# A change to a kernel

A Trainium2 kernel in raw Bass. Each change is traced through the code before it is run; then its result is given, and at the end why.

## The inputs

From the reference program:

~~~python
D_MODEL = 1024
BATCH = 1
SEQ = 512
DEPTH = 2
SSM_GROUP = 16
N_GROUPS = D_MODEL // SSM_GROUP
SSM_STATE = 64
N_HEADS = 16
HEAD_DIM = D_MODEL // N_HEADS
ATTN_DIM = N_HEADS * HEAD_DIM
D_FF = 4 * D_MODEL
Q_BLOCK = 128
N_A_LAYERS = DEPTH // 2
N_B_LAYERS = DEPTH - N_A_LAYERS
RMS_EPS = 1e-6
DT_MIN = 1e-3
DT_MAX = 1e-1
DEPTH_2 = 1
MEM_LEN = 256
DIFF_HEADS = 8
DIFF_HEAD_DIM = 64
DIFF_V_DIM = 2 * DIFF_HEAD_DIM
DIFF_QK_WIDTH = DIFF_HEADS * 2 * DIFF_HEAD_DIM
DIFF_WIDTH = DIFF_HEADS * DIFF_V_DIM
CONV_WIDTH = D_MODEL
CONV_K = 3
MEM_HEADS = 4
MEM_HEAD_DIM = 256
MEM_WIDTH = MEM_HEADS * MEM_HEAD_DIM
N_BRANCH = 3
D_FF_2 = 4 * D_MODEL
NORM_EPS = 1e-6
MASK_VALUE = -1e30
SPLIT_SIZES = (DIFF_QK_WIDTH, DIFF_QK_WIDTH, DIFF_WIDTH, 3 * CONV_WIDTH, MEM_WIDTH, N_BRANCH * D_MODEL)
SPLIT_POINTS = tuple(int(v) for v in np.cumsum(SPLIT_SIZES)[:-1])
PROJ_WIDTH = int(sum(SPLIT_SIZES))
_drawn_inputs = setup_inputs
def setup_inputs(seed=0):
    out = dict(first_inputs(seed))
    for name, value in second_inputs(seed + 1).items():
        if name != "x":
            out[name + "_2"] = value
    return out
def setup_inputs(seed=0):
    import zlib
    import numpy as np
    out = dict(_drawn_inputs(seed))
    spreads = {}
    factors = {'ssm_a_re': 64.0,
     'norm_mem_g_2': 8.0,
     'q_norm_g_2': 6.577,
     'k_norm_g_2': 6.163,
     'lam_k1_2': 2.997,
     'lam_q2_2': 24.141,
     'lam_k2_2': 64.0,
     'subln_g_2': 11.855,
     'mq_norm_g_2': 8.0,
     'mk_norm_g_2': 8.0,
     'norm_mlp_g_2': 3.802}
    for name, (base, spread) in spreads.items():
        noise = np.random.default_rng([zlib.crc32(name.encode()), seed]).standard_normal(out[name].shape)
        drawn = base * np.exp(spread * noise) if base else spread * noise
        out[name] = __import__('jax').numpy.asarray(drawn.astype(out[name].dtype))
    for name, factor in factors.items():
        out[name] = (out[name] * factor).astype(out[name].dtype)
    return out
~~~

## The kernel

This version passes the check below. Parts that the changes do not touch are left out, as marked.

~~~python
import math
from contextlib import ExitStack
import numpy as np
import concourse.bass as bass
from concourse import mybir
F32 = mybir.dt.float32
F32R = mybir.dt.float32r
ACT = mybir.ActivationFunctionType
ALU = mybir.AluOpType
AX = mybir.AxisListType
P = 128
D = 1024
L = 512
KC = D // P
# ... lines 15 to 17 left out
EPS = 1e-6
G = 64
GC = 16
NS = 64
CH = P // GC
NK = L // CH
GB = 8
BATCHES = G // GB
SB = 16
SI = NK // SB
ZP = 4
# ... lines 29 to 31 left out
DH = 8
MH = 4
ML = 256
MB = ML // P
# ... lines 36 to 44 left out
FIRST, COUNT, NSLAB = {}, dict(STAGES), 0
for _n, _c in STAGES:
    FIRST[_n] = NSLAB
    NSLAB += _c
RAW = 4
MEM_SLABS, MEM_PAIRS, MEM_ROWS = 16, 8, 4
VECS = ["mlp0", "mix1", "kv", "mlp1", "final", "mix_2", "memg", "mlp_2", "cw0", "cw1", "cw2", "bg0", "bg1", "bg2"]
# ... lines 52 to 55 left out
class Slab:
    def __init__(self, at, idx, it, body):
        self.at, self.idx, self.it, self.body = at, idx, it, body
    def done(self, d=0):
        n = self.at + d + 1
        return n if self.it is None else self.it * self.body + n
    def raw_full(self, d=0):
        n = 16 * ((self.at + d) // RAW + 1)
        return n if self.it is None else self.it * (16 * self.body // RAW) + n
    def chunk(self, per=1):
        n = self.idx // per
        return n if self.it is None else self.it * (self.body // per) + n
class Counts:
    def __init__(self):
        self.n, self.it, self.per = {}, None, {}
    def up(self, sem, by=1):
        self.n[sem] = self.n.get(sem, 0) + by
        return self.now(sem)
    def now(self, sem, d=0):
        n = self.n.get(sem, 0) + d
        return n if self.it is None or not self.per.get(sem) else self.it * self.per[sem] + n
def loop(eng, cnt, times, per):
    before = {s: cnt.n.get(s, 0) for s in per}
    with eng.Fori(0, times) as it:
        cnt.it, cnt.per = it, per
        yield it
        cnt.it, cnt.per = None, {}
# ... lines 83 to 85 left out
def slabs(eng, cnt, name, per, body=4, peel=0):
    first, count = FIRST[name], COUNT[name]
    if first + count == NSLAB:
        peel = count // body
    for s in range(min(peel * body, count)):
        yield Slab(first + s, s, None, 0)
    turns = count // body - peel
    if count % body or turns < 2:
        for s in range(peel * body, count):
            yield Slab(first + s, s, None, 0)
        return
    for it in loop(eng, cnt, turns, per):
        for s in range(body):
            yield Slab(first + peel * body + s, peel * body + s, it, body)
def two_blocks(nc, a):
    ctx = ExitStack()
    base = 16512
    KB = 1024
    def at(name, off, shape, dt=F32):
# ... lines 105 to 111 left out
    XH, XL = at("x_hi", P1 * KB, [KC, L], F32R), at("x_lo", (P1 + 16) * KB, [KC, L], F32R)
    AH, AL = at("a_hi", P2 * KB, [KC, L], F32R), at("a_lo", (P2 + 16) * KB, [KC, L], F32R)
    QH, QL = at("q_hi", P3 * KB, [KC, L], F32R), at("q_lo", (P3 + 16) * KB, [KC, L], F32R)
    KH, KL = at("k_hi", P4 * KB, [KC, L], F32R), at("k_lo", (P4 + 16) * KB, [KC, L], F32R)
    VH2, VL2 = at("v2_hi", P2 * KB, [TB, D], F32R), at("v2_lo", (P2 + 16) * KB, [TB, D], F32R)
# ... lines 117 to 131 left out
    MX = at("mem_x", P2 * KB, [KC, ML])
    KR, VR = at("mem_k_raw", (P2 + 8) * KB, [KC, ML]), at("mem_v_raw", (P2 + 16) * KB, [MB, D])
# ... lines 134 to 143 left out
    U = ss("ssm_u", G * NK * 4, [G, NK])
    V = ss("ssm_v", G * NK * 4, [G, NK])
# ... lines 146 to 148 left out
    Cre, Cim, B0, DK = (at(n, i * G * GC * 4, [G, GC]) for i, n in enumerate(("c_re", "c_im", "b_0", "d_diag")))
    CL = ss("ssm_cl", G * CH * GC * 4, [G, CH, GC])
    Y = ss("ssm_y", G * NK * 4, [G, NK])
    USQ = at("ssm_usq", so - 3 * G * NK * 4, [G, NK])
    ME, MST = at("mem_early", so - 8 * KB, [KC, ML]), at("mem_stage", so - 16 * KB, [MEM_ROWS, 2 * ML])
# ... lines 154 to 156 left out
    KP = ss("ssm_kp", 2 * GB * (2 * CH - 1) * GC * 4, [2, GB, 2 * CH - 1, GC])
# ... lines 158 to 181 left out
    RB = sm("rms", [L])
    T, T2, SQ, ACC, PSQ = (sm(n, [L]) for n in ("t", "t2", "sq", "acc", "psq"))
    VAL = at("val", (P2 + 28) * KB, [L])
    ident = sm("ident", [P])
    onesd = sm("ones", [P])
# ... lines 187 to 189 left out
    VECT, COLT = sm("vecs", [len(VECS), KC]), sm("cols", [len(COLS)])
    vec = {n: VECT[:, i, :] for i, n in enumerate(VECS)}
# ... lines 192 to 203 left out
    SA = {}
# ... lines 205 to 210 left out
    with ctx:
        LIN = [pb("lin0"), pb("lin1")]
        SCP = ctx.enter_context(nc.psum_tensor("sc", [P, 2 * 512], F32))
        SC = [SCP[:, 0:512], SCP[:, 512:1024], pb("sc2")]
        CS = [SC[0][:, 0:P], SC[2][:, 0:2 * P], SC[0][:, P:L], SC[1][:]]
        BANKS = ((3,), (2, 0), (1,))
        TRP = ctx.enter_context(nc.psum_tensor("tr", [P, 2 * 512], F32))
        TR = [TRP[:, 0:512], TRP[:, 512:1024], pb("tr2")]
        AUX = TR[2]
# ... lines 220 to 223 left out
        for i, n in enumerate("fr fi var rms".split()):
            SA[n] = SC[2][:, i * G:(i + 1) * G]
# ... lines 226 to 232 stand in the diff
        s_raw = [sem(f"raw_full{i}") for i in range(RAW)]
        s_hi, s_lo = sem("w_hi_done"), sem("w_lo_done")
        s_used, s_evac = sem("slab_used"), sem("slab_evac")
        s_x, s_hid = sem("x_ready"), sem("hid_ready")
        s_t, s_h = sem("t_ready"), sem("h_ready")
        s_step, s_astep, s_pstep = sem("dve_step"), sem("act_step"), sem("pool_step")
        s_in = [sem(f"in{i}") for i in range(7)]
        s_out = sem("out_written")
        s_ss, s_ms, s_v, s_rt = sem("sumsq_ready"), sem("meansq_ready"), sem("var_ready"), sem("root_ready")
        s_sig, s_sq, s_tp = sem("sig_ready"), sem("square_ready"), sem("transposed")
# ... lines 243 to 247 left out
        s_ph, s_pl, s_o, s_oh = sem("probs_hi"), sem("probs_lo"), sem("attn_out"), sem("attn_hi")
        s_tab, s_b0, s_cl, s_wt, s_wtt, s_wi = (sem(n) for n in ("tables_ready", "b0_ready", "cl_ready", "wt_ready", "wt_transposed", "wi_ready"))
        s_k, s_kp, s_vk, s_vr, s_yk = (sem(n) for n in ("kernels_done", "kp_ready", "inflow_done", "inflow_read", "within_done"))
        s_mt = [sem(f"mt_full{i}") for i in range(2)]
        s_u, s_usq, s_usum = (sem(n) for n in ("u_ready", "u_squares", "u_sum"))
        s_pow, s_xt, s_kd = (sem(n) for n in ("powers_ready", "power_tables", "kp_d_added"))
        s_state, s_y2, s_z = (sem(n) for n in ("states_ready", "y2_done", "z_ready"))
        s_zd, s_zb = ([sem(f"{n}{i}") for i in range(ZP)] for n in ("z_dram", "zb_full"))
        s_mg = sem("merged_ready")
        s_memin = sem("mem_in")
        s_cols, s_me, s_mex = sem("cols_in"), sem("mem_early_in"), sem("mem_scaled")
        s_mw = [sem(f"mem_w{i}") for i in range(RAW)]
        s_mu, s_mread, s_mst, s_kvr = sem("mem_slab_used"), sem("mem_pair_read"), sem("mem_stored"), sem("mem_kv_raw_in")
# ... lines 261 to 267 left out
        def toeplitz_rows(eng, b, j):
            eng.dma_start(MT[j * GC:(j + 1) * GC, b % 2, :, :],
                          KP[0:GC, b % 2, :, j:j + CH, :].rearrange("p g j c -> p g (j c)")).then_inc(s_mt[b % 2], 16)
# ... lines 271 to 277 stand in the diff
                sp.dma_start(raw[:, slot, :], a["w"][bass.ds(slab, 1), :, :].rearrange("a p n -> (a p) n")).then_inc(full, 16)
            sp.dma_start(COLT[:], a["cols"]).then_inc(s_cols, 16)
            sp.wait_ge(s_in[0], 16)
            for dst, name in ((Bre, "b_re"), (Bim, "b_im")):
                sp.dma_start(dst[:], a[name]).then_inc(s_in[5], 16)
# ... lines 283 to 291 left out
            def mem_store(p):
                sp.wait_ge(s_mread, p + 1)
                sp.dma_start(a["kv"][p], mem_stage[p]).then_inc(s_mst, 16)
            def weights(s):
                sp.wait_ge(s_mu, MEM_SLABS - RAW + s + 1)
                load(s, s, s_raw[s])
            for i in range(RAW):
                mem_load(i)
            def mem_next(p):
# ... lines 301 to 321 stand in the diff
                             a["z"][h * D // ZP:(h + 1) * D // ZP].rearrange("(n p) t -> p n t", p=P)).then_inc(s_zb[h], 16)
            for h in range(ZP):
# ... lines 324 to 335 stand in the diff
                        sp.wait_ge(s_lo, it * RAW + (s + 1 - RAW))
                        load(s, it * RAW + s, s_raw[s])
# ... lines 338 to 347 left out
            first, last = (qkv0 + 6) // RAW * RAW, -(-(qkv0 + 30) // RAW) * RAW
# ... lines 349 to 364 left out
        def _(pe):
            c = Counts()
            def linear(sl, xh, xl, cols=L, mid=None, ready=None, mid_at=3):
                b = (sl.at) % 2
                pe.wait_ge(s_lo, sl.done())
                if sl.at >= 2:
                    pe.wait_ge(s_evac, sl.done(-2))
                out = LIN[b][:, 0:cols]
                for k in range(KC):
                    if ready is not None:
                        pe.wait_ge(s_x, ready(k))
                    if k == mid_at and mid is not None:
                        mid()
                    w = slice(k * P, (k + 1) * P)
                    nc.tensor.matmul(out, WH[:, b, w], xh[:, k, 0:cols], start=(k == 0), stop=False)
                    nc.tensor.matmul(out, WH[:, b, w], xl[:, k, 0:cols], start=False, stop=False)
                    last = nc.tensor.matmul(out, WL[:, b, w], xh[:, k, 0:cols], start=False, stop=(k == KC - 1))
                last.then_inc(s_used, 1)
# ... lines 383 to 389 left out
            def stage(name, xh, xl, cols=L, ready=None, norm=False, mid=None, mid_at=3):
                first = ready is not None
                second = None
                for sl in slabs(pe, c, name, {}, peel=int(first)):
# ... lines 394 to 398 left out
                    first = False
            mem_at = [0]
            def memory(n):
                for i in range(mem_at[0], mem_at[0] + n):
                    slab, k = divmod(i, KC)
                    pair, half = divmod(slab, 2)
                    bank = MB_OF[pair]
# ... lines 406 to 422 left out
            for h in range(2):
                pe.wait_ge(s_usq, h + 1)
                for b in range(h * BATCHES // 2, (h + 1) * BATCHES // 2):
                    last = nc.tensor.matmul(AUX[:], bo16, USQ[:, b * GB:(b + 1) * GB, :].rearrange("p g k -> p (g k)"),
                                            start=(b == 0), stop=(b == BATCHES - 1))
            last.then_inc(s_usum, 1)
# ... lines 429 to 435 stand in the diff
                if b == 0:
                    pe.wait_ge(s_mread, 2)
# ... lines 438 to 448 left out
                                            start=True, stop=True)
                last.then_inc(s_vk, 1)
# ... lines 451 to 459 stand in the diff
                if b:
                    pe.wait_ge(s_kp, 2 * b)
# ... lines 462 to 464 left out
                                            CL[:, at_g, :, :].rearrange("p j c -> p (j c)"), start=True, stop=True)
                last.then_inc(s_k, 1)
# ... lines 467 to 481 stand in the diff
                        pe.wait_ge(s_state, part)
                for g in range(GB):
                    at_g = b * GB + g
                    last = nc.tensor.matmul(WB[b][:, g * NK:(g + 1) * NK], CL[:, at_g, :, :].rearrange("p j c -> p (j c)"),
                                            S[:, at_g, :], start=False, stop=(g == GB - 1))
                last.then_inc(s_y2, 1)
            kernels(0)
# ... lines 489 to 508 stand in the diff
                pe.wait_ge(s_lo, sl.done())
                for k in chunks_of:
                    pe.wait_ge(s_x, z_ready(k))
                    w = slice(k * P, (k + 1) * P)
                    nc.tensor.matmul(LIN[sl.idx][:], WH[:, sl.idx, w], QH[:, k, :], start=(k == 0), stop=False)
                    nc.tensor.matmul(LIN[sl.idx][:], WH[:, sl.idx, w], QL[:, k, :], start=False, stop=False)
# ... lines 515 to 526 stand in the diff
            def mlp(name):
                ready = chunks()
                hid0 = c.now(s_hid)
                buf = [(AH, AL), (QH, QL)]
                for part in ("up0", "up1", "down0", "up2", "down1", "up3", "down2", "down3"):
                    q = int(part[-1])
                    if part[:-1] == "up":
                        stage(f"{name}.{part}", XH, XL, L, ready, True)
                        ready = None
# ... lines 536 to 540 left out
            def to_keys(name, xh, xl, cols=L, blocks=TB, first=None, behind=None):
# ... lines 542 to 547 left out
                for sl in slabs(pe, c, name, {s_x: 4}, peel=1):
                    def mid():
# ... lines 550 to 675 left out
            def final_mean_squares():
                pe.wait_ge(s_xcomb, 1)
                nc.tensor.matmul(AUX[:], onesd[:], SQ[:], start=True, stop=True).then_inc(s_ms, 1)
                nc.tensor.matmul(TR[1][:], onesd[:], ACC[:], start=True, stop=True).then_inc(s_ms, 1)
# ... lines 680 to 686 stand in the diff
                    mid = first if i == 0 else final_mean_squares if late else (lambda: means(i - 1))
                    if before_last is not None and i == COUNT[name] - 1:
                        before_last()
                    linear(Slab(FIRST[name] + i, i, None, 0), xh, xl, cols, mid, None if i else ready)
                    if late:
                        means(0)
                return lambda: means(COUNT[name] - 1)
# ... lines 694 to 712 left out
            tail = head_norm("dif_q", bo64, XH, XL, ready=chunks())
# ... lines 714 to 719 stand in the diff
                if h == 0:
                    pe.wait_ge(s_x, c.now(s_x))
# ... lines 722 to 727 left out
                causal_values(TR[0], VH2, VL2, D_PH, D_PL, slice(h * P, (h + 1) * P))
# ... lines 729 to 744 stand in the diff
            for mb in range(MB):
                last = nc.tensor.matmul(TR[1][:, mb * HD:(mb + 1) * HD], ACC[:, mb * P:(mb + 1) * P], onesd[:, 0:HD],
# ... lines 747 to 808 left out
        def _(act):
# ... lines 810 to 826 left out
            def root_and_half_square(y, ms, t, per):
                root(y, ms, per)
                act.wait_ge(s_rt, c.now(s_rt))
                nc.scalar.activation(t, y, ACT.Square, scale=0.5 ** 0.5).then_inc(s_rt, 1)
                c.up(s_rt)
# ... lines 832 to 839 left out
            nc.scalar.activation(SA["sin"], SA["th"], ACT.Sin).then_inc(s_astep, 1)
            nc.scalar.activation(SA["cos"], SA["ph"], ACT.Sin).then_inc(s_astep, 1)
            act.wait_ge(s_in[6], 16)
# ... lines 843 to 852 stand in the diff
                    act.wait_ge(s_mst, 16 * (p - MEM_ROWS + 1))
                if p == MEM_PAIRS - 2:
                    act.wait_ge(s_cl, BATCHES)
                nc.scalar.activation(mem_stage[p], MB_OF[p][:], ACT.Copy).then_inc(s_mread, 1)
# ... lines 857 to 862 stand in the diff
                nc.scalar.activation(y[top], LI[top, j, :], ACT.Copy, scale=-1.0).then_inc(s_xt, 1)
                nc.scalar.activation(y[bot], LR[bot, j, :], ACT.Copy).then_inc(s_xt, 1)
            root(SA["rms_a"], SA["var"], D, s_v)
            act.wait_ge(s_rt, c.now(s_rt))
# ... lines 867 to 879 left out
            def inflow_read(b):
                act.wait_ge(s_vk, b + 1)
                nc.scalar.activation(V[:, b * GB:(b + 1) * GB, :].rearrange("p g k -> p (g k)"), IN[:], ACT.Copy).then_inc(s_vr, 1)
            inflow_weights(0)
# ... lines 884 to 892 stand in the diff
                if b >= 2:
                    act.wait_ge(s_mt[b % 2], 16 * CH * (b // 2))
                for j in range(2):
                    nc.scalar.activation(KP[0:GC, b % 2, 4 * j:4 * j + 4, CH - 1:, :].rearrange("p g j c -> p g (j c)"),
# ... lines 897 to 909 stand in the diff
            def z_split(h):
# ... lines 911 to 926 stand in the diff
                return t[:, bass.ds(n, 1), :].rearrange("p a t -> p (a t)") if not isinstance(n, int) else t[:, n, :]
            def gain(name, n):
                v = vec[name]
# ... lines 930 to 960 left out
            def keys(name, dst, blocks=TB, behind=None):
                for sl in slabs(act, c, name, {s_tp: 4}, peel=int(behind is not None)):
                    split_hi(sl)
                    if behind is not None and sl.idx == 0:
                        behind()
                    act.wait_ge(s_tp, c.up(s_tp))
                    hi(dst[:, 0:blocks, bass.ds(sl.chunk() * P, P)], TR[0][:, 0:blocks * P].rearrange("p (b d) -> p b d", b=blocks))
# ... lines 968 to 1047 left out
            act.wait_ge(s_gfm, 1)
            mlp("mlp2", (("final_mix", XH),), True)
# ... lines 1050 to 1056 stand in the diff
                        hi(dst[:, i, :], bufs[i % len(bufs)][:, 0:cols])
                for i in range(COUNT[name]):
# ... lines 1059 to 1062 left out
                    nc.scalar.activation(SQ[:, 0:cols], bufs[i % len(bufs)][:, 0:cols], ACT.Square).then_inc(s_sq, 1)
                    if i and i % group == 0:
                        his(i - group)
# ... lines 1066 to 1076 stand in the diff
                act.wait_ge(s_t, c.up(s_t))
                hi(QH[:, n, :], T[:])
            for h in range(DH):
                conv = [Slab(FIRST["conv"] + 3 * h + i, 3 * h + i, None, 0) for i in range(3)]
# ... lines 1081 to 1092 left out
                act.wait_ge(s_o, c.up(s_o))
                nc.scalar.activation(T[:], TR[0][:], ACT.Copy).then_inc(s_oh, 1)
# ... lines 1095 to 1114 stand in the diff
            nc.scalar.activation(KEYR[:], KEYM, ACT.Abs_reciprocal_sqrt, bias=epsc[:, 0:1]).then_inc(s_keyr, 1)
            def heads(t, n):
# ... lines 1117 to 1169 left out
        def _(dve):
            c = Counts()
            TT, STT, TS = nc.vector.tensor_tensor, nc.vector.scalar_tensor_tensor, nc.vector.tensor_scalar
            def after(ins):
                ins.then_inc(s_step, 1)
                dve.wait_ge(s_step, c.up(s_step))
            def f32(ap):
                return ap.bitcast(F32)
            def split_lo(sl):
                if sl.at + 2 >= NSLAB: return
                b, r = (sl.at + 2) % 2, (sl.at + 2) % RAW
                dve.wait_ge(s_hi, sl.done(2))
                TT(WL[:, b, :], raw[:, r, :], f32(WH[:, b, :]), ALU.subtract).then_inc(s_lo, 1)
# ... lines 1183 to 1191 left out
            def split_read():
                dve.wait_ge(s_x, c.now(s_x))
# ... lines 1194 to 1196 left out
            def refine(y, ms, t, eps):
                after(STT(out=t, in0=y, scalar=-0.5, in1=y, op0=ALU.mult, op1=ALU.mult))
                after(STT(out=t, in0=ms, scalar=eps, in1=t, op0=ALU.add, op1=ALU.mult))
                after(STT(out=y, in0=t, scalar=1.5, in1=y, op0=ALU.add, op1=ALU.mult))
            def minus_inv_rms(y, ms, cols, per):
                t = T2[:, 0:cols]
                dve.wait_ge(s_rt, c.up(s_rt, 2))
                after(STT(out=t, in0=ms, scalar=EPS * per / D, in1=t, op0=ALU.add, op1=ALU.mult))
                after(STT(out=y, in0=t, scalar=-1.5, in1=y, op0=ALU.add, op1=ALU.mult))
# ... lines 1206 to 1379 left out
            def keys(name, rb, h, l, cols=L, blocks=TB, behind=None):
                for sl in slabs(dve, c, name, {s_h: 4, s_x: 4}, peel=int(behind is not None)):
                    dve.wait_ge(s_used, sl.done())
                    TT((T, T2)[sl.idx % 2][:, 0:cols], LIN[sl.at % 2][:, 0:cols], rb, ALU.mult).then_inc(s_evac, 1)
                    split_lo(sl)
                    if behind is not None and sl.idx == 0:
                        behind()
                    s = bass.ds(sl.chunk() * P, P)
                    lo(l[:, 0:blocks, s], TR[0][:, 0:cols].rearrange("p (b d) -> p b d", b=blocks), h[:, 0:blocks, s], s_x)
# ... lines 1389 to 1437 left out
            def causal_max(comp=0):
                for bank in BANKS:
                    dve.wait_ge(s_sc, c.up(s_sc))
                    for qb in bank:
                        i = nc.vector.tensor_reduce(mx[:, comp, qb:qb + 1], CS[qb], axis=AX.X, op=ALU.max, negate=True)
                    i.then_inc(s_mx, 1)
# ... lines 1444 to 1514 left out
            for n in ("mq0", "mq1", "mk0", "mk1"):
                scale = -(2 * P / D) ** 0.5 * ((2 * P) ** -0.5 if n[1] == "q" else 1.0)
                i = TS(col[n], col[n], scale, None, ALU.mult)
            after(i)
            dve.wait_ge(s_rt, c.up(s_rt))
            after(TT(nlam[:], lam2[:, 1:2], lam2[:, 0:1], ALU.subtract))
            after(TS(nlam[:], nlam[:], -LAM_INIT, None, ALU.add))
# ... lines 1522 to 1535 stand in the diff
                for i in range(COUNT[name]):
# ... lines 1537 to 1545 stand in the diff
                        split_lo(sl)
                    if i % group < group - 1:
# ... lines 1548 to 1565 stand in the diff
                after(TS(rs[:, 1, :], rs[:, 1, :], nlam[:], None, ALU.mult))
# ... lines 1567 to 1578 left out
            for h in range(DH):
                conv = [Slab(FIRST["conv"] + 3 * h + i, 3 * h + i, None, 0) for i in range(3)]
# ... lines 1581 to 1727 left out
        def _(pool):
            c = Counts()
            g_ = nc.gpsimd
            def after(ins):
                ins.then_inc(s_pstep, 1)
                pool.wait_ge(s_pstep, c.up(s_pstep))
# ... lines 1734 to 1752 left out
            after(g_.affine_select(out=b16, in_=b16, compare_op=ALU.is_ge, fill=0.0, base=0,
                                   pattern=[[-GC, CH], [0, GC]], channel_multiplier=1))
# ... lines 1755 to 1764 stand in the diff
                def chan(t):
                    return t[:, b * GB:(b + 1) * GB, :].unsqueeze(2).to_broadcast([P, GB, CH, GC])
                clb = CL[:, b * GB:(b + 1) * GB, :, :]
# ... lines 1768 to 1780 stand in the diff
                else:
# ... lines 1782 to 1811 left out
def kernel(**inputs):
# ... lines 1813 to 1821 left out
        up, down = cols(w1), [cols(w2[q * D:(q + 1) * D]) for q in range(QUARTERS)]
# ... lines 1823 to 1829 left out
    part = [win[i * KC:(i + 1) * KC] for i in range(10)]
# ... lines 1831 to 1859 left out
    skip = np.zeros((P, G), np.float32)
# ... lines 1861 to 1873 left out
        mem=x["mem_2"][0].T.reshape(KC, P, ML).transpose(1, 0, 2))
    arrays = {n: np.ascontiguousarray(v) for n, v in arrays.items()}
    aps = {n: nc.dram_tensor(n, v.shape, F32, kind="ExternalInput").ap() for n, v in arrays.items()}
    aps["z"] = nc.dram_tensor("z_scratch", (D, L), F32, kind="Internal").ap()
    aps["kv"] = nc.dram_tensor("kv_scratch", (MEM_PAIRS, P, 2 * ML), F32, kind="Internal").ap()
    aps["out"] = nc.dram_tensor("out", (P, KC, L), F32, kind="ExternalOutput").ap()
# ... lines 1880 to 1882 left out
~~~

## The check

Each version is built for the chip and then run in the instruction-level simulator with its race detector on. The run must end, and the outputs must be finite and agree with the reference within bounds. A version can fail by a data race, a semaphore race, a deadlock, NaN or inf, wrong values, a read of memory that it has not written, or a refusal by the build. The simulator fills memory that was never written with NaN and refuses most reads of bytes that still belong to an earlier tile.

## Change 1, to the kernel above

~~~diff
--- before.py
+++ after.py
@@ -226,7 +226,7 @@
         TBA = SCP[:].rearrange("p (g c) -> p g c", c=GC)
         IN = SC[2]
         KEYM = TR[1][:, 0:MB * HD].rearrange("p (b c) -> p b c", b=MB)[:, :, 0]
-        MB_OF = [TR[0], TR[1], TR[2], TR[2], SC[2], TR[2], SC[0], SC[1]]
+        MB_OF = [TR[0], TR[1], TR[2], TR[2], SC[2], TR[2], SC[0], TR[0]]
         WB = (LIN[0], LIN[1], TR[0], TR[1], SC[2], TR[2], SC[0], SC[1])
         def sem(name):
             return ctx.enter_context(nc.semaphore(name))
@@ -271,7 +271,7 @@
         def z_store(eng, h, j):
             g = slice(h * G // ZP, (h + 1) * G // ZP)
             eng.dma_start(a["z"][h * D // ZP:(h + 1) * D // ZP, j * NK:(j + 1) * NK].rearrange("(g c) k -> c g k", c=GC),
-                          Y[j * GC:(j + 1) * GC, g, :]).then_inc(s_zd[h], 16)
+                          (Y if h < ZP // 2 else V)[j * GC:(j + 1) * GC, g, :]).then_inc(s_zd[h], 16)
         @block.sync
         def _(sp):
             def load(slot, slab, full):
@@ -301,21 +301,19 @@
                 for i in range(2):
                     mem_load(RAW + 2 * p + i)
                 mem_store(p)
-            for p in range(4):
+            for p in range(3):
                 mem_next(p)
             for b in range(BATCHES):
-                if b in (2, 4):
-                    mem_next(3 + b // 2)
+                if b in (2, 5, 7):
+                    mem_next((b + 4) // 2)
                 sp.wait_ge(s_kd, b + 1)
                 if b >= 2:
                     sp.wait_ge(s_yk, b - 1)
                 for j in range(CH):
                     toeplitz_rows(sp, b, j)
-            def weights_next(p):
-                mem_store(MEM_PAIRS - 2 + p)
-                for i in range(2):
-                    weights(2 * p + i)
-            weights_next(0)
+            mem_store(MEM_PAIRS - 2)
+            for i in range(2):
+                weights(i)
             def z_load(h):
                 sp.wait_ge(s_zd[h], 16 * CH)
                 sp.dma_start(ZB[:, h * KC // ZP:(h + 1) * KC // ZP, :],
@@ -324,12 +322,13 @@
                 sp.wait_ge(s_z, (h + 1) * BATCHES // ZP)
                 for j in range(CH // 2 + (h == ZP - 1)):
                     z_store(sp, h, j)
-                if h == 0:
-                    weights_next(1)
                 if h:
                     z_load(h - 1)
+            weights(2)
             z_load(ZP - 1)
             sp.dma_start(R[:], a["x_b"]).then_inc(s_in[1], 16)
+            weights(3)
+            mem_store(MEM_PAIRS - 1)
             def loads(first, last):
                 with sp.Fori(first // RAW, last // RAW) as it:
                     for s in range(RAW):
@@ -429,7 +428,7 @@
             pe.wait_ge(s_mex, KC)
             memory(32)
             pe.wait_ge(s_v, 3)
-            memory(8)
+            memory(2)
             pe.wait_ge(s_u, 1)
             def transposes(b):
                 pe.wait_ge(s_wt, b + 1)
@@ -451,9 +450,8 @@
             transposes(0)
             for b in range(1, BATCHES):
                 transposes(b)
-                memory(2 if b == 3 else 3)
+                memory(2)
                 inflow(b - 1)
-            memory(4)
             inflow(BATCHES - 1)
             def kernels(b):
                 pe.wait_ge(s_cl, b + 1)
@@ -467,15 +465,12 @@
             def within(b):
                 pe.wait_ge(s_mt[b % 2], 16 * CH * (b // 2 + 1))
                 if WB[b] in MB_OF:
-                    pe.wait_ge(s_mread, max(p for p in range(MEM_PAIRS) if MB_OF[p] is WB[b]) + 1)
+                    pe.wait_ge(s_mread, max(p for p in range(MEM_PAIRS - 1) if MB_OF[p] is WB[b]) + 1)
                 for g in range(GB):
                     last = nc.tensor.matmul(WB[b][:, g * NK:(g + 1) * NK], MT[:, b % 2, g, :], U[:, b * GB + g, :],
                                             start=(g == 0), stop=False)
                 last.then_inc(s_yk, 1)
             pe.wait_ge(s_b0, 2)
-            def keep_clock(bank, n):
-                for _ in range(n):
-                    nc.tensor.matmul(bank[:], ident[:], U[:, 0:GB, :].rearrange("p g k -> p (g k)"), start=True, stop=True)
             def outflow(b):
                 for part in range(1, len(PARTS)):
                     if b * GB == PARTS[part - 1]:
@@ -489,20 +484,19 @@
             pe.wait_ge(s_vr, BATCHES)
             memory(4)
             kernels(1)
-            for b, n in enumerate((12, 8, 8, 0, 0, 0)):
+            for b, n in enumerate((12, 6, 6, 6, 6, 8)):
                 kernels(b + 2)
                 memory(n)
+                if b + 2 == BATCHES - 1:
+                    pe.wait_ge(s_kp, 2 * BATCHES)
+                    memory(4)
                 within(b)
-            pe.wait_ge(s_kp, 2 * BATCHES)
-            memory(20)
+            memory(12)
             for b in range(2):
                 outflow(b)
+            within(7)
             within(6)
-            memory(12)
-            for b in range(2, 6):
-                outflow(b)
-            within(7)
-            for b in range(6, BATCHES):
+            for b in range(2, BATCHES):
                 outflow(b)
             z_ready = chunks()
             def glu_part(sl, chunks_of):
@@ -515,12 +509,11 @@
                     last = nc.tensor.matmul(LIN[sl.idx][:], WL[:, sl.idx, w], QH[:, k, :], start=False, stop=(k == KC - 1))
                 if chunks_of[-1] == KC - 1:
                     last.then_inc(s_used, 1)
-            pe.wait_ge(s_z, 4)
+            pe.wait_ge(s_z, 3)
+            memory(16)
             for part in (range(0, KC - 2), range(KC - 2, KC)):
                 for i in range(2):
                     glu_part(Slab(FIRST["glu"] + i, i, None, 0), part)
-                if part[0] == 0:
-                    keep_clock(WB[2], 2)
             for sl in slabs(pe, c, "glu", {}, peel=1):
                 if sl.idx >= 2 or sl.it is not None:
                     linear(sl, QH, QL)
@@ -680,7 +673,8 @@
             def head_norm(name, ones, xh, xl, cols=L, group=1, ready=None, first=None, before_last=None):
                 def means(i):
                     pe.wait_ge(s_sq, c.up(s_sq))
-                    nc.tensor.matmul(AUX[:, 0:cols], ones[:], SQ[:, 0:cols],
+                    out = AUX if i != 1 or ready is None else TR[0]
+                    nc.tensor.matmul(out[:, 0:cols], ones[:], SQ[:, 0:cols],
                                      start=i % group == 0, stop=i % group == group - 1).then_inc(s_ms, 1)
                 for i in range(COUNT[name]):
                     late = i == 1 and ready is not None
@@ -714,6 +708,9 @@
             tail = head_norm("dif_k", bo64, XH, XL, first=tail, before_last=first_scores)
             c.up(s_x, 2 * KC)
             tail = to_keys("dif_v", XH, XL, first=tail, behind=second_scores)
+            def head_mean_square():
+                pe.wait_ge(s_sq, c.up(s_sq))
+                nc.tensor.matmul(AUX[:], onesd[:], SQ[:], start=True, stop=True).then_inc(s_ms, 1)
             for h in range(DH):
                 for i in range(2):
                     linear(Slab(FIRST["conv"] + 3 * h + i, 3 * h + i, None, 0), XH, XL, mid=tail if h + i == 0 else None)
@@ -729,16 +726,19 @@
                 if h + 1 < DH:
                     pe.wait_ge(s_e, c.up(s_e, TB))
                     dif_scores(h + 1, 1)
-                pe.wait_ge(s_sq, c.up(s_sq))
-                nc.tensor.matmul(AUX[:], onesd[:], SQ[:], start=True, stop=True).then_inc(s_ms, 1)
+                if h + 1 < DH:
+                    head_mean_square()
             c.up(s_x, 2 * DH)
+            def last_head():
+                pe.wait_ge(s_x, c.now(s_x))
             def mixed(name, xh, xl):
                 for sl in slabs(pe, c, name, {}, peel=1):
                     if sl.idx % 2 == 0:
-                        linear(sl, XH, XL)
+                        linear(sl, XH, XL, mid=head_mean_square if sl.idx == 0 else None, mid_at=4)
+                    elif sl.idx == 1:
+                        pe.wait_ge(s_x, c.now(s_x, -1))
+                        linear(sl, xh, xl, mid=last_head, mid_at=KC - 1)
                     else:
-                        if sl.idx == 1:
-                            pe.wait_ge(s_x, c.now(s_x))
                         linear(sl, xh, xl)
             mixed("dif_o", QH, QL)
             mean_square(ML)
@@ -843,10 +843,6 @@
             for h in range(2):
                 g = slice(h * G // 2, (h + 1) * G // 2)
                 nc.scalar.activation(USQ[:, g, :], U[:, g, :], ACT.Square).then_inc(s_usq, 1)
-            act.wait_ge(s_in[2], 16)
-            act.wait_ge(s_me, 16)
-            for k in range(KC):
-                nc.scalar.activation(ME[:, k, :], ME[:, k, :], ACT.Copy, scale=vec["memg"][:, k:k + 1]).then_inc(s_mex, 1)
             def mem_read(p):
                 act.wait_ge(s_mu, 2 * (p + 1))
                 if MEM_ROWS <= p < MEM_PAIRS - 2:
@@ -857,6 +853,11 @@
             top, bot = slice(0, NS), slice(NS, P)
             act.wait_ge(s_pow, 1)
             for first, x, y in ((0, XT, YT), (1, XTP, YTP)):
+                if first:
+                    act.wait_ge(s_in[2], 16)
+                    act.wait_ge(s_me, 16)
+                    for k in range(KC):
+                        nc.scalar.activation(ME[:, k, :], ME[:, k, :], ACT.Copy, scale=vec["memg"][:, k:k + 1]).then_inc(s_mex, 1)
                 j = slice(first, first + CH)
                 nc.scalar.activation(x[top], LR[top, j, :], ACT.Copy).then_inc(s_xt, 1)
                 nc.scalar.activation(x[bot], LI[bot, j, :], ACT.Copy).then_inc(s_xt, 1)
@@ -884,9 +885,7 @@
             for b in range(1, BATCHES):
                 inflow_weights(b)
                 inflow_read(b - 1)
-                if b == 3:
-                    mem_read(2)
-            mem_read(3)
+            mem_read(2)
             inflow_read(BATCHES - 1)
             def kernels(b):
                 act.wait_ge(s_k, b + 1)
@@ -897,13 +896,13 @@
                                          SC[j][0:GC, :].rearrange("p (g n) -> p g n", g=4), ACT.Copy).then_inc(s_kp, 1)
             for b in range(BATCHES):
                 kernels(b)
-                if b in (2, 4):
-                    mem_read(3 + b // 2)
+                if b in (2, 5, 7):
+                    mem_read((b + 4) // 2)
             mem_read(6)
             def gelus(h):
                 for b in range(h * BATCHES // ZP, (h + 1) * BATCHES // ZP):
                     act.wait_ge(s_y2, b + 1)
-                    nc.scalar.activation(Y[:, b * GB:(b + 1) * GB, :].rearrange("p g k -> p (g k)"), WB[b][:], ACT.Gelu_apprx_tanh).then_inc(s_z, 1)
+                    nc.scalar.activation((Y if h < ZP // 2 else V)[:, b * GB:(b + 1) * GB, :].rearrange("p g k -> p (g k)"), WB[b][:], ACT.Gelu_apprx_tanh).then_inc(s_z, 1)
                 act.wait_ge(s_z, (h + 1) * BATCHES // ZP)
                 for j in range(CH // 2 + (h == ZP - 1), CH):
                     z_store(act, h, j)
@@ -911,16 +910,15 @@
                 act.wait_ge(s_zb[h], 16)
                 for k in range(h * KC // ZP, (h + 1) * KC // ZP):
                     hi(QH[:, k, :], ZB[:, k, :])
-            act.wait_ge(s_mst, 16 * (MEM_PAIRS - 2))
-            gelus(0)
-            mem_read(MEM_PAIRS - 1)
-            for h in range(1, ZP):
+            act.wait_ge(s_mst, 16 * (MEM_PAIRS - 1))
+            for h in range(ZP):
                 gelus(h)
             act.wait_ge(s_state, len(PARTS) - 1)
             split_hi(Slab(-2, 0, None, 0))
             z_split(0)
             z_split(1)
             split_hi(Slab(-1, 0, None, 0))
+            mem_read(MEM_PAIRS - 1)
             z_split(2)
             z_split(3)
             def row(t, n):
@@ -1050,7 +1048,7 @@
             split_hi(Slab(FIRST["dif_q"], 0, None, 0))
             root(RB[:], AUX[:], None)
             root(PSQ[:], TR[1][:])
-            def head_norm(name, dst, bufs, cols=L, group=1, per=D, before_last=None):
+            def head_norm(name, dst, bufs, cols=L, group=1, per=D, before_last=None, pair_first=False):
                 def his(first):
                     for i in range(first, first + group):
                         act.wait_ge(s_t, c.up(s_t))
@@ -1066,11 +1064,12 @@
                     if sl.at != FIRST["dif_q"]:
                         split_hi(sl)
                     if i % group == group - 1:
-                        root_and_half_square(ACC[:, 0:cols], AUX[:, 0:cols], T2[:, 0:cols], per)
+                        ms = TR[0] if pair_first and i == 1 else AUX
+                        root_and_half_square(ACC[:, 0:cols], ms[:, 0:cols], T2[:, 0:cols], per)
                     else:
                         act.wait_ge(s_ms, c.up(s_ms))
                 his(COUNT[name] - group)
-            head_norm("dif_q", QH, (T, VAL))
+            head_norm("dif_q", QH, (T, VAL), pair_first=True)
             head_norm("dif_k", KH, (T, VAL), before_last=lambda: causal_exps(D_E[0], 0))
             keys("dif_v", VH2, behind=lambda: causal_exps(D_E[1], 1))
             def dif_out(n):
@@ -1095,20 +1094,28 @@
                 nc.scalar.activation(SQ[:], TR[0][:], ACT.Square).then_inc(s_sq, 1)
                 root_and_half_square(ACC[:], AUX[:], T2[:], 2 * HD)
             dif_out(DH - 1)
+            def memory_in(i):
+                if i == 0:
+                    act.wait_ge(s_evac, FIRST["conv"] + COUNT["conv"])
+                    act.wait_ge(s_o, c.now(s_o))
+                    act.wait_ge(s_mst, 16 * MEM_PAIRS)
+                    act.dma_start(MX[:], a["mem"]).then_inc(s_memin, 16)
+                    for h in range(MH):
+                        act.dma_start(KR[:, 2 * h:2 * h + 2, :].rearrange("p j m -> p (j m)"), a["kv"][h]).then_inc(s_kvr, 16)
+                if i == 2:
+                    for h in range(MH):
+                        act.dma_start(VR[:, :, 2 * h * P:2 * (h + 1) * P],
+                                      a["kv"][MH + h].rearrange("p (b d) -> p b d", b=MB)).then_inc(s_kvr, 16)
             def mixed(name, b):
-                for sl in slabs(act, c, name, {s_mg: 2}):
+                for sl in slabs(act, c, name, {s_mg: 2}, peel=1):
                     split_hi(sl)
                     if sl.idx % 2 == 0:
                         act.wait_ge(s_evac, sl.done())
                         nc.scalar.activation(SQ[:], T[:], ACT.Sigmoid, bias=gain(b, sl.chunk(2))).then_inc(s_sig, 1)
+                        if sl.it is None:
+                            memory_in(sl.idx)
                     else:
                         c.up(s_mg)
-            act.wait_ge(s_evac, FIRST["conv"] + COUNT["conv"])
-            act.wait_ge(s_o, c.now(s_o))
-            act.dma_start(MX[:], a["mem"]).then_inc(s_memin, 16)
-            for h in range(MH):
-                act.dma_start(KR[:, 2 * h:2 * h + 2, :].rearrange("p j m -> p (j m)"), a["kv"][h]).then_inc(s_kvr, 16)
-                act.dma_start(VR[:, :, 2 * h * P:2 * (h + 1) * P], a["kv"][MH + h].rearrange("p (b d) -> p b d", b=MB)).then_inc(s_kvr, 16)
             mixed("dif_o", "bg0")
             root(MRB[:], AUX[:, 0:ML])
             act.wait_ge(s_keym, 1)
@@ -1522,14 +1529,14 @@
             residual("fox_o", "mlp1")
             dve.wait_ge(s_gfm, 1)
             mlp("mlp2", (("final_mix", XH, XL),))
-            split_lo(Slab(FIRST["dif_q"], 0, None, 0))
             dve.wait_ge(s_xsum, 1)
             STT(out=SQ[:], in0=ACC[:], scalar=EPS, in1=PSQ[:], op0=ALU.mult, op1=ALU.add).then_inc(s_xcomb, 1)
+            split_lo(Slab(FIRST["dif_q"], 0, None, 0))
             inv_root(RB[:], AUX[:], T2[:], EPS * EPS)
             resid_root = c.up(s_rt)
             def norm_resid(n):
                 STT(out=R[:, n, :], in0=R[:, n, :], scalar=gain("final", n), in1=PSQ[:], op0=ALU.mult, op1=ALU.mult).then_inc(s_rnorm, 1)
-            def head_norm(name, rb, gs, h, l, bufs, cols=L, group=1, per=D, before_last=None, in_last=None):
+            def head_norm(name, rb, gs, h, l, bufs, cols=L, group=1, per=D, before_last=None, in_last=None, pair_first=False):
                 def los(first):
                     for i in range(first, first + group):
                         lo(l[:, i, :], bufs[i % len(bufs)][:, 0:cols], h[:, i, :], s_x)
@@ -1537,9 +1544,10 @@
                     sl = Slab(FIRST[name] + i, i, None, 0)
                     if before_last is not None and i == COUNT[name] - 1:
                         before_last()
-                    dve.wait_ge(s_used, sl.done())
-                    split_read()
-                    TT(bufs[i % len(bufs)][:, 0:cols], LIN[sl.at % 2][:, 0:cols], rb, ALU.mult).then_inc(s_evac, 1)
+                    for n in range(2 * i if pair_first and i < 2 else i, 2 if pair_first and i == 0 else i + 1):
+                        dve.wait_ge(s_used, FIRST[name] + n + 1)
+                        split_read()
+                        TT(bufs[n % len(bufs)][:, 0:cols], LIN[(FIRST[name] + n) % 2][:, 0:cols], rb, ALU.mult).then_inc(s_evac, 1)
                     if i and i % group == 0:
                         los(i - group)
                     if sl.at != FIRST["dif_q"]:
@@ -1548,18 +1556,20 @@
                         continue
                     if in_last is not None and i == COUNT[name] - 1:
                         in_last()
-                    minus_inv_rms(ACC[:, 0:cols], AUX[:, 0:cols], cols, per)
+                    minus_inv_rms(ACC[:, 0:cols], (TR[0] if pair_first and i == 1 else AUX)[:, 0:cols], cols, per)
                     dve.wait_ge(s_evac, sl.done())
                     for j in range(group):
                         s = bufs[(i - group + 1 + j) % len(bufs)][:, 0:cols]
                         STT(out=s, in0=s, scalar=col[gs[j]], in1=ACC[:, 0:cols], op0=ALU.mult, op1=ALU.mult).then_inc(s_t, 1)
                         c.up(s_t)
                 los(COUNT[name] - group)
-            head_norm("dif_q", RB[:], ["qg"], QH, QL, (T, VAL))
+            head_norm("dif_q", RB[:], ["qg"], QH, QL, (T, VAL), pair_first=True)
             head_norm("dif_k", RB[:], ["kg"], KH, KL, (T, VAL), before_last=causal_max)
-            dve.wait_ge(s_rt, resid_root)
-            refine(PSQ[:], TR[1][:], T2[:], EPS)
-            keys("dif_v", RB[:], VH2, VL2, behind=lambda: causal_max(1))
+            def behind_first_values():
+                causal_max(1)
+                dve.wait_ge(s_rt, resid_root)
+                refine(PSQ[:], TR[1][:], ACC[:], EPS)
+            keys("dif_v", RB[:], VH2, VL2, behind=behind_first_values)
             def dif_probs():
                 dve.wait_ge(s_e, c.up(s_e, 2 * TB))
                 after(nc.vector.reciprocal(rs[:], sums[:]))
@@ -1755,10 +1765,22 @@
             after(g_.affine_select(out=b16, in_=b16, compare_op=ALU.is_ge, fill=0.0, base=GC - 1,
                                    pattern=[[GC, CH], [0, GC]], channel_multiplier=-1))
             pool.sem_inc(s_const, 1)
+            pool.wait_ge(s_in[0], 16)
+            pool.wait_ge(s_xt, 2)
+            after(g_.tensor_tensor(SA["skip_g"][0:GC], SA["skip"][0:GC], SA["gain"][0:GC], ALU.mult))
+            after(g_.tensor_tensor(DK[0:GC], SA["skip_g"][0:GC].unsqueeze(2).to_broadcast([GC, G, GC]),
+                                   ident[0:GC, 0:GC].unsqueeze(1).to_broadcast([GC, G, GC]), ALU.mult))
+            def lag_zero(b):
+                pool.wait_ge(s_kp, 2 * (b + 1))
+                lag0 = KP[0:GC, b % 2, :, CH - 1, :]
+                g_.tensor_tensor(lag0, lag0, DK[0:GC, b * GB:(b + 1) * GB, :], ALU.add).then_inc(s_kd, 1)
             pool.wait_ge(s_in[4], 32)
             pool.wait_ge(s_usum, 1)
             pool.wait_ge(s_xt, 4)
             for b in range(BATCHES):
+                if b == BATCHES - 1:
+                    lag_zero(0)
+                    lag_zero(1)
                 def tab(t):
                     return (t[:, :, b * GB:(b + 1) * GB].rearrange("p j g -> p g j").unsqueeze(3)
                             .to_broadcast([P, GB, CH, GC]))
@@ -1768,13 +1790,8 @@
                 after(g_.tensor_tensor(clb, chan(Cre), tab(XT), ALU.mult))
                 after(g_.tensor_tensor(TC[:], chan(Cim), tab(YT), ALU.mult))
                 g_.tensor_tensor(clb, clb, TC[:], ALU.add).then_inc(s_cl, 1)
-            after(g_.tensor_tensor(SA["skip_g"][0:GC], SA["skip"][0:GC], SA["gain"][0:GC], ALU.mult))
-            after(g_.tensor_tensor(DK[0:GC], SA["skip_g"][0:GC].unsqueeze(2).to_broadcast([GC, G, GC]),
-                                   ident[0:GC, 0:GC].unsqueeze(1).to_broadcast([GC, G, GC]), ALU.mult))
-            for b in range(BATCHES):
-                pool.wait_ge(s_kp, 2 * (b + 1))
-                lag0 = KP[0:GC, b % 2, :, CH - 1, :]
-                g_.tensor_tensor(lag0, lag0, DK[0:GC, b * GB:(b + 1) * GB, :], ALU.add).then_inc(s_kd, 1)
+            for b in range(2, BATCHES):
+                lag_zero(b)
             def square_sum(src, n, cols=L, sq=PSQ):
                 if isinstance(n, int) and n == 0:
                     after(g_.tensor_tensor(ACC[:, 0:cols], src, src, ALU.mult))
~~~

### Trace

1. The diff in order.
 - MB_OF[7]: SC[1] to TR[0]. z_store and gelus use V for h>=2.
 - Sync: mem_next at b=2,5,7; weights(2), weights(3) and mem_store(7) move.
 - PE: memory counts, within order, keep_clock gone, s_z 3 before memory(16).
 - PE head_norm: means(1) goes to TR[0]. Head 7's mean square moves into dif_o.
 - ACT: ME scaling, mem_read places, s_mst 112, mem_read(7), memory_in.
 - DVE: xcomb before split_lo, pair_first evacuation, refine moved with ACC as temporary.
 - Pool: DK early, lag_zero(0), lag_zero(1) before the last CL batch.

2. Do the memory counts still total 16 slabs x KC 8 = 128? 32+2=34; seven times 2 gives 48; +4=52; 12,6,6,6,6,8 gives 64,70,76,82,88,96; +4=100; +12=112; +16=128. They do.

3. Does each mem_read get its s_mu? mem_read(2) needs s_mu 6 = 48 chunks, reached before inflow(7), and it precedes inflow_read(7). mem_read(3) needs 64, reached after kernels(2). mem_read(4) follows kernels(5) and needs 80; PE reaches 82 right after kernels(5). mem_read(5) follows kernels(7) and needs 96, reached before PE's `pe.wait_ge(s_kp, 2 * BATCHES)`; that wait is fed by ACT kernels(7), ahead of mem_read(5). mem_read(6) needs 112, before outflow(0). mem_read(7) needs 128, after s_z 3. No cycle here.

4. Sync against these. Slabs 8,9 load in mem_next(2) and are used from chunk 64. Slabs 10,11 load at b=2, used from chunk 80 in the trip with kernels(5). At b=5 mem_next(4) stores pair 4, which needs ACT past kernels(5); kernels(5) needs toeplitz 3 on s_mt[1], already issued. Slabs 12,13 load there, used from chunk 96. At b=7 mem_next(5) needs s_mread 6, from ACT after kernels(7), which needs toeplitz 5, issued at b=5. toeplitz 7 needs s_yk 6, the sixth being within(5). within(7) then has its rows. The chain advances.

5. Pool: lag_zero(0) and (1) need s_kp 4, so PE kernels(1), which needs s_cl 2 and s_vr 8. CL batches 0 to 6 precede it on Pool. kernels(7) alone needs s_cl 8. lag_zero(2) follows CL(7); sync asks s_kd 3 only then. Does anything before kernels(1) need s_cl 8? Only mem_read(6) does, after all kernels. It closes.

6. DK and skip_g are now written after s_in[0] and s_xt 2 in place of s_in[4], s_usum and s_xt 4. What else occupies the 12 to 16 KiB bytes, and SA's, lies in left-out lines. The printed lines show no conflict.

7. Banks. Pair 6 uses SC[0]: its first chunk, 96, follows s_kp 16, so kernels no longer use SC[0]. within(6) waits s_mread 7. within(7) in SC[1] follows s_kp 16. Pair 7 in TR[0], which is WB[2], follows s_z 3, when gelu 2 has read it; range(MEM_PAIRS - 1) makes within(2) wait for pair 0 only. glu writes LIN 0 and 1, read by gelus 0 and 1, also under s_z 3. Pair 7's read on ACT precedes z_split(2), which glu's last chunks need, so later TR[0] writers follow.

8. V as gelu output: could DVE still read V? gelu(b) waits s_y2 b+1; outflow(b) waits s_state for its part before using S, and S comes from V's groups. Batches 4 to 7 land on groups 32 to 63, whose states are ready. The state code is left out, but the wait reaches the reader.

9. Tail of that phase. weights(0), weights(1) need s_mu 13, 14 (104, 112 chunks), both before the z stores. weights(2) needs 120, after z_load(2); memory(16) stands behind s_z 3. z_load(3) follows, and ACT z_split(3) comes after mem_read(7), which needs no later sync item. mem_store(7) comes last on sync. Whether mem_stage[7] meets R is in left-out lines. s_mst 112 equals the seven stores issued by then.

10. ME scaling moves behind s_pow. PE waits s_mex KC before memory(32). The s_pow producer is not printed; PE has already given s_usum by then, so the visible order has no loop.

11. dif_q pair_first. DVE i=0: range(0,2) evacuates slabs 0 into T and 1 into VAL; i=1: range(2,2) is empty; i=2: range(2,3). PE linear(1) needs evac of the previous stage's slab, not slab 0, so n=1's s_used arrives: its mid waits s_xcomb, which DVE issues earlier still. Could ACT's second square lead PE to overwrite AUX while DVE reads it for i=0? means(1) goes to TR[0], matched on ACT and DVE. Could ACT's root for i=1 overwrite ACC or T2 still in use? his(0) waits s_t first, after DVE's STT. means(2) returns to AUX behind evac of slab 2, after minus_inv_rms(1).

12. split_lo after xcomb: linear(2) needs its WL, linear(1) does not. The s_hi wait stays. VAL overlaps AL, last read by down2, before dif_q in PE's program order; the Trainium skill's TensorE page states matmuls start and complete in program order, and s_used covers them.

13. refine now uses ACC behind causal_max(1), with T holding slab 0. ACC's last use is dif_k's STT on DVE. TR[1] is not written by the printed dif_v reads, which are of TR[0].

14. Head 7: PE issues head_mean_square at k=4 of dif_o slab 0. ACT's root waits on that s_ms; its split for that slab came two slabs earlier, so no loop shows. s_sq and s_ms keep order. Slab 1 waits s_x minus one, then the full count before k=7, the only chunk of head 7.

15. memory_in: the loads follow s_evac over all conv slabs and s_o, so VH2 and VL2 have been read; s_mst 128 orders kv DRAM. s_kvr still totals 128; peel=1 makes idx 0 and 2 static. The consumer's wait is left out.

16. Weighing: waits and counts come out consistent, and the banks that move have matching guards. The riskiest new access is gelu into V, closed by the s_state wait behind s_y2. What remains is hidden aliasing of DK, mem_stage[7] and R. The forecast is a pass.

Verdict before the run: it passes the check (chance of passing: 75 in 100).

### Result

The version passed the check. It also gave the right result on a Trainium2 chip.

## Why change 1 passed

A near version failed with a semaphore race:

~~~text
SemaphoreRace: SP (I-301) increments semaphore 189:mem_stored from 96 to 112 and is not ordered after Activation (I-9843)'s wait for it >= 96, which can be met by SP (I-289) (incremented it to 96) and also by this update: on hardware the wait may pass after either.
~~~

From that version to this one (the hunks that bear on the fault; 15 others are left out):

~~~diff
--- before.py
+++ after.py
@@ -904,5 +911,5 @@
                 for k in range(h * KC // ZP, (h + 1) * KC // ZP):
                     hi(QH[:, k, :], ZB[:, k, :])
-            act.wait_ge(s_mst, 16 * (MEM_PAIRS - 2))
+            act.wait_ge(s_mst, 16 * (MEM_PAIRS - 1))
             for h in range(ZP):
                 gelus(h)
~~~

The weakest place is the wait ahead of the gelus, `act.wait_ge(s_mst, 16 * (MEM_PAIRS - 1))`. With eight pairs it asks for 112, which is all seven stores that can be issued by then. The eighth, `mem_store(MEM_PAIRS - 1)`, waits for `s_mread` 8. That comes from `mem_read(MEM_PAIRS - 1)`, which stands later on ACT than this wait, so no increment can run past it.

The near version waited with `16 * (MEM_PAIRS - 2)`, 96. Its seventh store waits only for `s_mread` 7, from `mem_read(6)`, which ACT issues before the wait. The increment from 96 to 112 therefore had nothing ordering it after the wait, as the message says of I-301 against I-9843, and no printed wait orders it after the increments that the wait counted. I-289 and I-301 are likely the stores of pairs 5 and 6: the first stands in `mem_next` at `b == 7`, the second right after that batch's rows.

The rule behind the message: an update ordered neither before nor after a wait, nor after the increments that the wait counts, must not also be able to meet it. The DMA page gives the hazard behind it: with two DMAs in flight on one semaphore, the later one's engine completions can fill the count before the earlier has landed.

The kernel before the change also waited for 96, with pair 5 stored at `b == 4`.

The trace in hindsight. The forecast was right. Step 9 came nearest, with "s_mst 112 equals the seven stores issued by then", the fact that matters. It did not ask whether the eighth store could increment before the wait, so the semaphore race was closed only in part.

A false statement, in step 9: "mem_store(7) comes last on sync"; sync still has the `loads` loop of weight loads defined after it.

Steps 6, 8, 9, 10 and 15 leaned on left-out lines: the bytes of `DK`, the state code, `mem_stage[7]` against `R`, the `s_pow` producer and the consumer of `s_kvr`. The simulator pass and the right result on the chip settle these doubts for this version's run.

To carry over. When stores are moved later on a semaphore that another engine waits on, list every increment that can be issued before that wait and is not already ordered before it: the wait should count each of them that is not ordered after the increments it already counts, and the next increment should be ordered after the wait or after the increments it counts.
